# A change to a kernel

A Trainium2 kernel in Tile. Each change is traced through the code before it is run; then its result is given, and at the end why.

## The inputs

From the reference program:

~~~python
D_MODEL = 1024
BATCH = 1
SEQ = 1024
DEPTH = 1
DEC_BATCH = 8
DEC_SEQ = 8
PAST_LEN = 256
PAGE_SIZE = 128
RET_HEADS = 4
RET_DK = 128
RET_DV = 256
RET_QK = RET_HEADS * RET_DK
RET_V = RET_HEADS * RET_DV
RET_CHUNK = 128
ROPE_BASE = 10000.0
POOL_WINDOWS = (2, 4, 8, 16)
POOL_GROUPS = 4
POOL_GDIM = 128
POOL_WIDTH = POOL_GROUPS * POOL_GDIM
POOL_BUF = 15
NSA_HEADS = 8
NSA_KV_HEADS = 2
NSA_GROUP = NSA_HEADS // NSA_KV_HEADS
NSA_DH = 64
NSA_WIDTH = NSA_HEADS * NSA_DH
NSA_KV = NSA_KV_HEADS * NSA_DH
L_CMP = 32
L_SEL = 64
N_SEL = 16
WINDOW = 512
Q_BLOCK = 128
FORCE_SCORE = 1e4
N_BUCKETS = 32
MAX_DIST = 128
EPS = 1e-6
IN_SIZES = (RET_QK, RET_QK, RET_V, RET_V,
            POOL_WIDTH, POOL_WIDTH,
            NSA_WIDTH, NSA_KV, NSA_KV, NSA_KV, NSA_KV, NSA_KV, NSA_KV, 3 * NSA_HEADS, NSA_WIDTH,
            3 * D_MODEL)
D_IN = sum(IN_SIZES)
kernel_name = "hybrid_retention_pool_nsa_decoder_step"
~~~

The reference program's inputs, by name, type and shape:

~~~text
x_prompt: float32 [1, 1024, 1024]
x_sample: float32 [8, 8, 1024]
state_ret: float32 [1, 8, 4, 128, 256]
state_pool: float32 [1, 8, 15, 512]
cache_win: float32 [1, 8, 256, 2, 2, 64]
cache_cmp: float32 [1, 20, 128, 2, 2, 64]
cache_sel: float32 [1, 20, 128, 2, 2, 64]
page_table: int32 [8, 2]
norm_gain: float32 [1, 1024]
w_in: float32 [1, 1024, 8984]
w_pool: float32 [1, 4, 128, 128]
pool_scale: float32 [1, 512]
pe_cmp: float32 [1, 32, 2, 2, 64]
w_ck: float32 [1, 64, 64]
w_cv: float32 [1, 64, 64]
w_br_a: float32 [1, 1024, 1024]
w_br_b: float32 [1, 512, 1024]
w_br_c: float32 [1, 512, 1024]
w_out: float32 [1, 1024, 1024]
rel_bias: float32 [32, 8]
final_gain: float32 [1024]
~~~

## The kernel

This version passes the check below. Parts that the changes do not touch are left out, as marked.

~~~python
import math
from collections import deque
from itertools import chain, islice
from contextlib import ExitStack, contextmanager, nullcontext
import numpy as np
import concourse.bass as bass
import concourse.tile as tile
from concourse import mybir
F32 = mybir.dt.float32
F16 = mybir.dt.float16
BF16 = mybir.dt.bfloat16
I32 = mybir.dt.int32
AF = mybir.ActivationFunctionType
ALU = mybir.AluOpType
PSUM = bass.MemoryType.PSUM
DRAM = bass.MemoryType.DRAM
P = 128
# ... lines 18 to 31 left out
R_PJ, R_SA, R_SB = 3, 3, 2
# ... lines 33 to 59 left out
def shape_constants():
# ... lines 61 to 101 left out
    for g, w in enumerate((2, 4, 8, 16)):
# ... lines 103 to 105 left out
class Kern:
    def __init__(self, ctx, tc, d, stage=99):
        self.tc = tc
        self.nc = tc.nc
        self.d = d
        self.ctx = ctx
        self.stage = stage
        self.n = 0
        self.wq = tc.nc.sync
        self.wn, self.wp3 = {}, None
        self.post = None
        self.marks = {}
    def nm(self, s):
        self.n += 1
        return f"{s}_{self.n}"
    @contextmanager
    def behind(self):
        with ExitStack() as es:
            for x in list(self.marks.values()):
                es.enter_context(self.tc.issue_after(x.ins))
            yield
    def pool(self, es, name, bufs=1, space=None, side=None):
        kw = {"reuse_waits": "tile"}
        if space is not None:
            kw["space"] = space
        if side is not None:
            kw["side"] = side
        return es.enter_context(self.tc.tile_pool(name=name, bufs=bufs, **kw))
    def run(self):
        ctx = self.ctx
        right = ExitStack()
        self.setup(ctx)
        with ExitStack() as es:
            self.kvstore(es)
            with ExitStack() as e1:
                self.phase_kv(e1)
            rp = self.pool(right, "gate", side="right")
            self.ga = rp.tile([P, 8, NG, 2, 32], F16, tag="ga", name="ga", bufs=1)
            self.rp = rp
            self.gc = rp.tile([P, 4, NG, 2, 32], F16, tag="gc", name="gc", bufs=1)
            with ExitStack() as e1:
                sp = self.pool(e1, "attw", bufs=2)
                ps = self.pool(e1, "aps", bufs=1, space=PSUM)
                self.pjb = A_PJ
                self.wq = self.nc.scalar
# ... lines 151 to 158 stand in the diff
                    deque(fill, 0)
                self.eq = self.nc.sync
        with ExitStack() as eo:
            self.smc = self.pool(eo, "smc")
            self.pjb = R_PJ
            with ExitStack() as es:
                self.psb, ppj, psa = [self.pool(es, x, bufs=1, space=PSUM) for x in ("rpsb", "rppj", "rpsa")]
                self.retention(es, ppj, psa, right)
            self.gbp = self.pool(right, "gbp", side="right")
            self.gb = self.gbp.tile([P, 4, NG, 2, 32], F16, tag="gb", name="gb", bufs=1)
            with ExitStack() as es:
                psb, ps, pst = [self.pool(es, x, bufs=1, space=PSUM) for x in ("spsb", "sppj", "spst")]
                sp = self.pool(es, "smp", bufs=1)
                pool = self.pooling(es, ps, pst)
                next(pool)
                with self.behind():
                    self.sample_attention(sp, psb, pst)
                next(pool, None)
                self.out_weights(self.pool(es, "wout"))
        with ExitStack() as es:
            self.output(es)
        right.close()
        if self.post:
            self.post(self)
    def wtile(self, shape, dtype, tag):
        n = self.wn[tag] = self.wn.get(tag, -1) + 1
        if self.wp3 and n % 3 == 2:
            return self.wp3.tile(shape, dtype, tag=tag, name=self.nm(tag), bufs=1)
        return self.wp.tile(shape, dtype, tag=tag, name=self.nm(tag), bufs=2)
    def wsplit(self, hi, lo, raw):
        nc = self.nc
        a = nc.scalar.activation(hi, raw, AF.Copy, scale=WS)
        b = nc.vector.scalar_tensor_tensor(lo, raw, WS, hi, op0=ALU.mult, op1=ALU.subtract)
        return {"ACT": a, "DVE": b}
    def load_c(self, *srcs, out=None):
        nc = self.nc
        raw = self.wtile([P, 1024], F32, "raw")
        o = 0
        for src in srcs:
            n = src.shape[0]
            self.loaded = self.wq.dma_start(raw[:, o:o + n].rearrange("p (k c) -> p k c", c=P),
                                            src.rearrange("(k p) c -> p k c", p=P))
            o += n
# ... lines 202 to 204 left out
    def load_t(self, pool, cols, tag, bufs, out=None, spare=(), between=None):
        nc = self.nc
        n = sum(x[1] for x in cols)
# ... lines 208 to 227 left out
    def load_r(self, pool, h):
        hi, lo = [pool.tile([P, 8, 512], F16, tag="rw" + x, name=self.nm("rw" + x), bufs=2) for x in "hl"]
        w = self.d["w_in"][0]
        for k in range(8):
            raw = self.wtile([P, 1024], F32, "raw")
            r = slice(k * P, k * P + P)
# ... lines 234 to 248 left out
            self.marks["PE"] = nc.tensor.matmul(out, xl, hi[:, k, c0:c0 + n], start=False, stop=(k == 7))
    def cols2(self, out, xh, xl, hi, lo, c0, n):
        nc = self.nc
        n2 = n // 2
        for k in range(8):
            for a, b, c in ((xh, hi, 0), (xh, lo, 1), (xl, hi, 2)):
                for s in range(2):
                    cs = slice(c0 + s * n2, c0 + s * n2 + n2)
# ... lines 257 to 278 left out
        nc, d = self.nc, self.d
        self.cp = self.pool(es, "const")
        self.pp = self.pool(es, "persist")
        self.wp = self.pool(es, "wpipe")
        self.dr = self.pool(es, "scratch", space=DRAM)
        cp = self.cp
        self.ident = cp.tile([P, P], F32, name="ident")
        self.id16 = cp.tile([P, P], F16, name="id16")
        self.a4 = cp.tile([P, 4], F32, name="a4")
        self.half = cp.tile([P, 1], F32, name="half")
        nc.vector.memset(self.half, -0.5)
        self.xh = self.pp.tile([P, 8, NTOK], F16, tag="xh", name="xh", bufs=1)
        self.xl = self.pp.tile([P, 8, NTOK], F16, tag="xl", name="xl", bufs=1)
    def load_x(self, xp, t):
        nc, d = self.nc, self.d
        x = xp.tile([P, 1024], F32, tag="x", name=self.nm("x"), bufs=2)
        src = d["x_sample"].rearrange("b t c -> (b t) c") if t == 8 else d["x_prompt"][0, t * P:(t + 1) * P, :]
        if t == 0:
            nc.sync.dma_start(x[:, :512], src[:, :512])
            nc.sync.dma_start(x[:, 512:], src[:, 512:])
        else:
            nc.sync.dma_start(x[:self.tm(t)], src)
        return x
    def norm_first(self, xp, ps):
        nc, d = self.nc, self.d
        x = self.load_x(xp, 0)
        nc.sync.dma_start(self.ident, d["c_ident"])
        gcol = xp.tile([P, 8], F32, name="gcol", bufs=1)
        nc.sync.dma_start(gcol, d["gain_cols"])
        xs = xp.tile([P, 1024], F32, tag="xs", name=self.nm("xs"), bufs=2)
        ss = xp.tile([P, 2], F32, tag="ss", name=self.nm("ss"), bufs=2)
        nc.scalar.activation(xs[:, :512], x[:, :512], AF.Square, accum_out=ss[:, 0:1])
        nc.vector.tensor_tensor_reduce(out=xs[:, 512:], in0=x[:, 512:], in1=x[:, 512:], scale=1.0, scalar=0.0,
                                       op0=ALU.mult, op1=ALU.add, accum_out=ss[:, 1:2])
        nc.vector.tensor_tensor(ss[:, 0:1], ss[:, 0:1], ss[:, 1:2], op=ALU.add)
        self.rsqrt(ss[:, 1:2], ss[:, 0:1], 1.0 / 1024)
        dg = xp.tile([P, P], F32, name="dg", bufs=1)
        nc.vector.tensor_scalar(dg, self.ident, ss[:, 1:2], None, op0=ALU.mult)
        self.first = []
        for q in range(2):
            tp = ps.tile([P, 4, P], F32, tag="tk", name=self.nm("tp"), bufs=2)
            for k in range(4):
                kk = q * 4 + k
                nc.tensor.matmul(tp[:, k, :], x[:, kk * P:(kk + 1) * P], dg, start=True, stop=True)
# ... lines 323 to 328 stand in the diff
            self.first.append(dict(self.marks))
    def norm_tile(self, xp, ps, gain, t, x=None):
        nc, d = self.nc, self.d
        m = self.tm(t)
        if x is None:
            x = self.load_x(xp, t)
        xs = xp.tile([P, 1024], F32, tag="xs", name=self.nm("xs"), bufs=2)
        ss = xp.tile([P, 2], F32, tag="ss", name=self.nm("ss"), bufs=2)
        nc.scalar.activation(xs[:m], x[:m], AF.Square, accum_out=ss[:m, 0:1])
        self.rsqrt(ss[:m, 1:2], ss[:m, 0:1], 1.0 / 1024)
        nc.vector.scalar_tensor_tensor(xs[:m], x[:m], ss[:m, 1:2], gain[:m], op0=ALU.mult, op1=ALU.mult)
        if t >= N_DMA:
            xd = xp.tile([P, 2, 1024], F16, tag="xd", name=self.nm("xd"), bufs=1)
            nc.scalar.copy(xd[:m, 0], xs[:m])
            nc.vector.tensor_tensor(xd[:m, 1], xs[:m], xd[:m, 0], op=ALU.subtract)
            for a, dst in enumerate((self.xh, self.xl)):
                nc.sync.dma_start_transpose(dst[:, :, t * P:t * P + m], xd[:m, a])
            return
        for q in range(2):
            tp = ps.tile([P, 4, P], F32, tag="tk", name=self.nm("tp"), bufs=2)
            for k in range(4):
                kk = q * 4 + k
                nc.tensor.transpose(tp[:, k, :m], xs[:m, kk * P:(kk + 1) * P], self.ident[:m, :m])
            hi = self.xh[:, q * 4:q * 4 + 4, t * P:t * P + m]
            lo = self.xl[:, q * 4:q * 4 + 4, t * P:t * P + m]
            nc.scalar.copy(hi, tp[:, :, :m])
            nc.vector.tensor_tensor(lo, tp[:, :, :m], hi, op=ALU.subtract)
    def rsqrt(self, out, ss, scale):
        nc = self.nc
        m = out.shape[0]
        nc.vector.tensor_scalar(out, ss, scale, 1e-6, op0=ALU.mult, op1=ALU.add)
        nc.gpsimd.tensor_tensor(out, out, self.half[:m], op=ALU.pow)
    def kvstore(self, es):
        self.ac = self.pool(es, "attc")
        ac = self.ac
        self.vst = ac.tile([P, 8, 2, 2, 2, 64], F16, name="vst")
        self.kcst = ac.tile([P, 2, 2, 32], F16, name="kcst")
        self.vbd = ac.tile([P, 2, 2, 4, 64], F16, name="vbd")
        self.lnb = ac.tile([P, 1], F32, name="lnb")
        self.cfar = ac.tile([P, 8], F32, name="cfar")
        self.gate = ac.tile([P, 8, 24], F32, name="gate")
        self.wmask = ac.tile([P, P], BF16, name="wmask")
        self.idb = ac.tile([P, P], BF16, name="idb")
        ak = self.pool(es, "attk")
        self.kst = ak.tile([P, 8, 1024], F16, name="kst")
        self.qst = ak.tile([P, 8, 1024], F16, name="qst")
        ab = self.pool(es, "attb")
        self.tnear = ab.tile([P, 8, 256], F32, name="tnear")
        self.tcmp = ab.tile([P, 8, 60], F32, name="tcmp")
        pp = self.pp
        self.kns = pp.tile([P, 4, 64], F16, name="kns")
        self.vns = pp.tile([P, 2, 2, 64], F16, name="vns")
        self.qsd = self.dr.tile([P, 2, 8, 64], F16, name="qsd")
        self.gates = pp.tile([P, 4, 3], F32, name="gates")
        self.pm = pp.tile([P, 2], F32, name="pm")
# ... lines 384 to 396 stand in the diff
            nc.sync.dma_start(oh[s], d["c_onehot"][:, s * 512:s * 512 + 512])
        for s in range(4):
            nc.tensor.matmul(pt[32 * s:32 * s + 32], rb, oh[s], start=True, stop=True, tile_position=(0, 32 * s))
        bt = bp.tile([P, 512], F32, name="bt", bufs=1)
        nc.vector.tensor_copy(bt, pt)
        for s in range(4):
            nc.sync.dma_start(self.btab[:, s * 512:s * 512 + 512], bt[32 * s:32 * s + 8])
        wm = bp.tile([P, P], F32, name="wm", bufs=1)
        nc.sync.dma_start(wm, d["c_wmask"])
        nc.vector.tensor_copy(self.wmask, wm)
        with self.behind():
            nc.vector.tensor_copy(self.idb, self.ident)
        nc.vector.memset(self.lnb, LN_PS)
        cf = bp.tile([P, 8], F32, name="cf", bufs=1)
        nc.sync.dma_start(cf, d["rel_bias"][31:32, :].broadcast_to([P, 8]))
        nc.vector.tensor_scalar(self.cfar, cf, 8.0, None, op0=ALU.mult)
        nc.vector.tensor_copy(self.tcmp[:, :, 0:22], self.cfar[:, :, None].to_broadcast([P, 8, 22]))
        nc.vector.memset(self.tcmp[:, :, 32:60], NEG)
        for c in range(4):
            tr = bp.tile([P, 2, 289], F32, tag="tr", name=self.nm("tr"), bufs=1)
            nc.sync.dma_start(tr, self.bt_ap(Y0 - 127 + 2 * c * NY, [[1, P], [NY, 2], [1, 289]]))
            nc.gpsimd.tensor_copy(self.tnear[:, 2 * c:2 * c + 2], tr[:, :, 255::-1])
            nc.gpsimd.tensor_copy(self.tcmp[:, 2 * c:2 * c + 2, 22:32], tr[:, :, 288::-32])
    def cmp_weights(self, bp, ps):
        nc, d = self.nc, self.d
        pe = bp.tile([32, 256], F32, name="pe", bufs=1)
        nc.sync.dma_start(pe, d["pe_cmp"][0].rearrange("l a g d -> l (a g d)"))
        pt = ps.tile([P, 2], F32, tag="cm", name="pmps")
        for a in range(2):
            nc.tensor.matmul(pt[:, a:a + 1], pe[:, a * P:(a + 1) * P], self.a4[:32, 0:1], start=True, stop=True)
        nc.vector.tensor_copy(self.pm, pt)
        for g in range(2):
            for r in range(2):
                nc.sync.dma_start(self.wckd[g * 64:(g + 1) * 64, r, :], d["w_ck"][0])
            nc.sync.dma_start(self.wcvd[g * 64:(g + 1) * 64, :], d["w_cv"][0])
    def bt_ap(self, off, ap):
        b = self.btab[:, :]
        return bass.AP(tensor=b.tensor, offset=b.offset + off, ap=ap)
    def phase_kv(self, es):
        nc, d = self.nc, self.d
        wk = self.pool(es, "kvw")
        kp = self.pool(es, "kvp", bufs=2)
# ... lines 439 to 444 stand in the diff
                x = self.load_x(kp, 1)
                nc.sync.dma_start(gain, d["gain_rows"])
                with self.behind():
                    self.norm_tile(kp, ps, gain, 1, x)
        nq = [wk.tile([P, 8, 512], F16, name="nq" + x) for x in "hl"]
        spare = [x.rearrange("p k c -> p (k c)").bitcast(F32)[:, o:o + 1024] for x in nq for o in (0, 1024)]
        kh, kl = self.load_t(wk, [(C_KV, 792)], "kv", 1, spare=spare, between=between)
        cmt = kp.tile([P, 2, 32], F32, name="cmt", bufs=1)
        nc.sync.dma_start(self.a4, d["c_a4"])
        with self.behind():
            nc.vector.tensor_copy(self.id16, self.ident)
        for n in range(NT + 1):
            if n == 0:
                qh, ql = self.load_t(wk, [(C_NQ, 512)], "nq", 1, out=nq)
            if n + 2 < NT:
                self.norm_tile(kp, ps, gain, TILES[n + 2])
            if n == 0:
                self.cmp_weights(bp, ps)
            if n < NT:
                kvz = self.kv_tile(kp, bp, ps, kh, kl, TILES[n])
            if n:
                self.q_tile(kp, ps, qh, ql, TILES[n - 1])
            if n == NT:
                self.cmp_prompt(kp, ps, cmt)
            if n < NT and TILES[n] < 8:
# ... lines 470 to 480 stand in the diff
                    self.wng = self.load_c(d["w_in"][0][:, C_NG:C_NG + P])
    def cmp_prompt(self, kp, ps, cmt):
        nc = self.nc
# ... lines 484 to 500 stand in the diff
        m = self.tm(t)
        kvz = kp.tile([P, 792], F32, tag="kvz", name=self.nm("kvz"), bufs=2)
        pa = ps.tile([P, 512], F32, tag="pj", name=self.nm("pj"), bufs=3)
        self.proj_t(pa, kh, kl, t, 0, 512)
        self.evac(kvz, 0, pa, 512, m)
        pb = ps.tile([P, 512], F32, tag="pj", name=self.nm("pj"), bufs=3)
        self.proj_t(pb[:, :280], kh, kl, t, 512, 280)
        self.evac(kvz, 512, pb, 280, m)
        rows = slice(t * P, (t + 1) * P)
        if t < 8:
            dst = lambda n, r: od[n][0, 0, r].rearrange("s a g c -> s (a g c)")
            nc.gpsimd.dma_start(dst("o_cmp_p", rows), kvz[:, 0:256])
            nc.gpsimd.dma_start(dst("o_sel_p", rows), kvz[:, 256:512])
            if t >= 4:
                nc.gpsimd.dma_start(dst("o_win_p", slice(t * P - 512, t * P - 384)), kvz[:, 512:768])
        else:
            dst = lambda n: od[n][0].rearrange("b s a g c -> (b s) (a g c)")
            nc.gpsimd.dma_start(dst("o_cmp_s"), kvz[:64, 0:256])
            nc.gpsimd.dma_start(dst("o_sel_s"), kvz[:64, 256:512])
            for b in range(8):
                nc.gpsimd.dma_start(od["o_win_s"][0, b, 256:264].rearrange("s a g c -> s (a g c)"),
                                  kvz[b * 8:b * 8 + 8, 512:768])
        kd = kp.tile([P, 2, 2, 2, 2, 64], F16, tag="kd", name=self.nm("kd"))
        for br in range(2):
            kin = kvz[:m, 256 + 256 * br:384 + 256 * br].rearrange("p (g c) -> p g c", c=64)
            if t < 8:
                kin = kin[:, :, None, :].to_broadcast([m, 2, 2, 64])
                khi, klo = kd[:m, br, :, 0], kd[:m, br, :, 1]
            else:
                khi, klo = kd[:m, br, :, 0, 0], kd[:m, br, :, 0, 1]
            nc.scalar.copy(khi, kin)
            nc.vector.tensor_tensor(klo, kin, khi, op=ALU.subtract)
        tk = None if K_DMA <= t < 8 else ps.tile([P, 8, P], F16, tag="tk", name=self.nm("tk"), bufs=2)
        if tk is None:
            self.marks["SP"] = nc.sync.dma_start_transpose(self.kst[:, :, rows], kd.rearrange("p r g b a c -> p (r g b a c)"))
        elif t < 8:
            for c in range(8):
                nc.tensor.transpose(tk[:, c], kd[:, c // 4, (c // 2) % 2, c % 2].rearrange("p a c -> p (a c)"),
                                    self.id16)
            nc.vector.tensor_copy(self.kst[:, :, rows], tk)
        else:
            for c in range(4):
                nc.tensor.transpose(tk[:, c, :64], kd[:64, c // 2, c % 2, 0].rearrange("p a c -> p (a c)"),
                                    self.id16[:64, :64])
            nc.vector.tensor_copy(self.kns, tk[:, :4, :64])
        if t < 8:
            for br in range(2):
                vin = kvz[:, 384 + 256 * br:512 + 256 * br].rearrange("p (g c) -> p g c", c=64)
                nc.scalar.copy(self.vst[:, t, br, :, 0], vin)
                nc.vector.tensor_tensor(self.vst[:, t, br, :, 1], vin, self.vst[:, t, br, :, 0], op=ALU.subtract)
        else:
            for br in range(2):
                vin = kvz[:64, 384 + 256 * br:512 + 256 * br].rearrange("p (g c) -> p g c", c=64)
                vo = self.vns[br * 64:br * 64 + 64]
                vt = kp.tile([64, 2, 2, 64], F16, tag="vt", name=self.nm("vt"))
                nc.scalar.copy(vt[:, :, 0], vin)
                nc.vector.tensor_tensor(vt[:, :, 1], vin, vt[:, :, 0], op=ALU.subtract)
                nc.vector.tensor_copy(vo, vt)
        ge = kp.tile([P, 24], F32, tag="ge", name=self.nm("ge"))
# ... lines 560 to 563 left out
        else:
            gs = kp.tile([64, 24], F32, name="gs", bufs=1)
# ... lines 566 to 569 left out
            with nc.allow_non_contiguous_dma(reason="gates by (head, token) rows"):
# ... lines 571 to 578 left out
    def cmp_means(self, ps, kvz, cmt, t):
        nc = self.nc
        cmps = ps.tile([P, 2, 4], F32, tag="cm", name=self.nm("cm"))
        for a in range(2):
            nc.tensor.matmul(cmps[:, a, :], kvz[:, a * P:(a + 1) * P], self.a4, start=True, stop=True)
        for a in range(2):
            nc.vector.tensor_scalar(cmt[:, a, 4 * t:4 * t + 4], cmps[:, a, :], self.pm[:, a:a + 1], None, op0=ALU.add)
    def q_tile(self, kp, ps, qh, ql, t):
        nc = self.nc
        m = self.tm(t)
        rows = slice(t * P, (t + 1) * P)
        pq = ps.tile([P, 512], F32, tag="pj", name=self.nm("pj"), bufs=3)
        self.proj_t(pq, qh, ql, t, 0, 512)
        qs = kp.tile([P, 8, 2, 64], F16, tag="qs", name=self.nm("qs"))
# ... lines 593 to 597 left out
        else:
            qz = kp.tile([P, 1024], F32, tag="x", name="qz", bufs=2)[:64, :512]
            self.evac(qz, 0, pq, 512, m)
            qz = qz.rearrange("p (h c) -> p h c", c=64)
            nc.scalar.copy(qs[:64], qz[:, :, None, :].to_broadcast([64, 8, 2, 64]))
            qt = kp.tile([P, 8, 2, 64], F16, tag="qs8", name=self.nm("qs"), bufs=1)
            nc.vector.tensor_tensor(qt[:64, :, 0, :], qz, qs[:64, :, 0, :], op=ALU.subtract)
        if Q_DMA <= t < 8:
            nc.sync.dma_start_transpose(self.qst[:, :, rows], qs.rearrange("p h a c -> p (h a c)"))
# ... lines 607 to 610 left out
        if t < 8:
            nc.scalar.copy(self.qst[:, :, rows], tq)
            return
        qsts = kp.tile([P, 2, 8, 8, 8], F16, name="qsts", bufs=1)
        for h in range(8):
            nc.tensor.transpose(tq[:64, h, 64:], qt[:64, h, 0], self.id16[:64, :64])
        for a, r in ((0, P), (1, 64)):
            nc.scalar.copy(qsts[:r, a].rearrange("p b h t -> p h b t"),
# ... lines 619 to 654 left out
    def head_probs(self, i, r, sc, sp):
        nc = self.nc
        s, nm, l = sc
        ns, nw, np_ = self.cuts(i)
        turned = [None, None]
        for br, c0, d0, c1 in ((1, ns, ns, ns + nw), (0, 0, np_, ns)):
# ... lines 661 to 668 left out
            if w:
# ... lines 670 to 672 left out
                t = sp.tile([P, (10, 2 * max(ND))[br == 0], P], F16, tag=f"pt{br}", name=self.nm("pt"), bufs=NPT)
# ... lines 674 to 676 left out
    def head_values(self, i, g, r, s, turned, o, sp, ps):
# ... lines 678 to 682 left out
        for b0 in range(0, np_, 4):
# ... lines 684 to 689 left out
            nc.scalar.copy(ph[:, :n], tp[:, :n])
# ... lines 691 to 698 left out
    def cmp_attention(self, i, sp, ps):
        nc = self.nc
        rows = slice(i * P, i * P + P)
        s = ps.tile([P, 8, 32], F32, tag="s", name=self.nm("sc"), bufs=A_S)
        for h in range(8):
            for hl in range(2):
                nc.tensor.matmul(s[:, h, :], self.qst[:, h, rows], self.kcst[:, h // 4, hl, :],
# ... lines 706 to 720 left out
        nc.scalar.copy(pc[:, 0], tp)
        nc.vector.tensor_tensor(pc[:, 1], tp, pc[:, 0], op=ALU.subtract)
        o = ps.tile([P, 8, 64], F32, tag="tr", name=self.nm("oc"), bufs=A_TR)
        for g in range(2):
            vb = self.vbd[:, g].rearrange("p a h c -> p a (h c)")
# ... lines 726 to 735 left out
    def head_scores(self, i, g, r, sp, ps):
# ... lines 737 to 745 left out
        s = sp.tile([P, 1664], F32, tag="S", name=self.nm("S"), bufs=3)
# ... lines 747 to 775 left out
        nm = sp.tile([P, 2], F32, tag="nm", name=self.nm("nm"), bufs=4)
# ... lines 777 to 793 left out
    def head_out(self, i, g, ob, sp, ps):
# ... lines 795 to 798 left out
        self.gated(self.gc, slice(2 * g, 2 * g + 2), slice(4 * i, 4 * i + 4), tp, sp)
    def gated(self, dst, js, cs, src, pool, t=None):
# ... lines 801 to 805 left out
        if isinstance(src, list):
            for a in range(nj):
                for q in range(2):
                    cq = slice(32 * q, 32 * q + 32)
# ... lines 810 to 815 left out
        self.marks["ACT"] = nc.scalar.copy(dst[:, js, cs, 0, :], tv)
        self.marks["POOL"] = nc.gpsimd.tensor_tensor(dst[:, js, cs, 1, :], tv, dst[:, js, cs, 0, :], op=ALU.subtract)
    def silu_c(self, sp, dst, c0, ps, first=None):
# ... lines 819 to 823 left out
        for j in range(nj):
# ... lines 825 to 827 left out
            for s0, n in KSEG:
                pj = ps.tile([P, 512], F32, tag="pj", name=self.nm("pj"), bufs=self.pjb)
                for k in range(8):
                    self.proj_c(pj[:, :n], hi, lo, s0, n, range(k, k + 1))
# ... lines 832 to 834 left out
                nc.scalar.activation(th[:, :n], pj[:, :n], AF.Tanh, scale=1.0 / 128)
                o = f[:, j, s0:s0 + n]
                nc.vector.scalar_tensor_tensor(o, th[:, :n], 1.0, pj[:, :n], op0=ALU.add, op1=ALU.mult)
                yield
    def sample_prep(self, rp, ps):
        nc, d, sc = self.nc, self.d, self.smc
        ptab = rp.tile([P, 16], I32, name="ptab", bufs=1)
        pt = d["page_table"]
        nc.sync.dma_start(ptab, bass.AP(tensor=pt.tensor, offset=pt.offset, ap=[[0, P], [1, 16]]))
# ... lines 844 to 854 left out
        with nc.allow_non_contiguous_dma(reason="bias rows by head and token"):
            for b in range(2):
                pr = slice(b * 64, b * 64 + 64)
                nc.sync.dma_start(tr[pr, 0:256], self.bt_ap(Y0 + 1, [[NY, 8], [1, 8], [1, 256]]))
                nc.sync.dma_start(tr[pr, 256:264], self.bt_ap(Y0 - 7, [[NY, 8], [1, 8], [1, 8]]))
                for h in range(8):
                    pr2 = slice(b * 64 + h * 8, b * 64 + h * 8 + 8)
# ... lines 862 to 864 left out
        for b in range(2):
            pr = slice(b * 64, b * 64 + 64)
# ... lines 867 to 873 left out
        for c in range(18):
# ... lines 875 to 877 left out
            if c >= 2:
                raw = raws.pop(c - 2)
                cm = ps.tile([P, 2, 4], F32, tag="sa", name=self.nm("cms"), bufs=R_SA)
                for a in range(2):
                    nc.tensor.matmul(cm[:, a], raw[:, a * P:(a + 1) * P], self.a4, start=True, stop=True)
                for a in range(2):
                    nc.vector.tensor_scalar(cmts[:, a, 4 * c - 8:4 * c - 4], cm[:, a], self.pm[:, a:a + 1], None,
# ... lines 885 to 889 left out
        for g in range(2):
            gr = slice(g * 64, g * 64 + 64)
            kc = ps.tile([P, 64], F32, tag="sa", name=self.nm("kc"), bufs=R_SA)
            nc.tensor.matmul(kc, self.wckd[gr].rearrange("p a c -> p (a c)"), cmts[gr, 0, :], start=True, stop=True)
            nc.scalar.copy(kch[:, g], kc)
            nc.vector.tensor_copy(kcs[:64, g], kch[:64, g])
            nc.vector.tensor_tensor(kcs[64:, g], kc[64:], kch[64:, g], op=ALU.subtract)
            vc = ps.tile([64, 64], F32, tag="sa", name=self.nm("vc"), bufs=R_SA)
            nc.tensor.matmul(vc, cmts[gr, 1, :], self.wcvd[gr], start=True, stop=True)
            nc.scalar.copy(vcs[:, g, 0, :], vc)
            nc.vector.tensor_tensor(vcs[:, g, 1, :], vc, vcs[:, g, 0, :], op=ALU.subtract)
            yield
    def gather(self, out, name, c):
        rows = self.d[name][0].rearrange("n p a g c -> (n p) (a g c)")
        self.nc.gpsimd.indirect_dma_start(out=out, out_offset=None, in_=rows,
# ... lines 905 to 912 left out
    def sample_attention(self, sp, psb, ps):
# ... lines 914 to 919 left out
        for tt in range(4):
# ... lines 921 to 926 left out
            for b in range(2):
                kd = sp.tile([P, 4, 2, 2, 64], F16, tag="skd", name=self.nm("skd"))
                vo = vs[:, b].rearrange("p q r g a c -> p (q r) g a c")
                for c0, o in ((0, kd), (128, vo)):
                    x = raws[b][:, :, :, c0:c0 + 128].rearrange("p q r (g c) -> p (q r) g c", c=64)
                    nc.scalar.copy(o[:, :, :, 0], x)
# ... lines 933 to 936 left out
            for br in range(3):
                for a, kr in ((0, slice(0, P)), (1, slice(0, 64))):
                    fl = dict(start=(a == 0), stop=(a == 1))
                    for b in range(2):
                        for g in range(2):
                            r = slice(32 * (2 * b + g), 32 * (2 * b + g) + 32)
# ... lines 943 to 980 left out
            for dst, src in ((slice(0, 4), ta), (slice(4, 5), tb[:, 0:1])):
                nc.scalar.copy(ph[:, dst], src)
                nc.vector.tensor_tensor(pl[:, dst], src, ph[:, dst], op=ALU.subtract)
            nc.scalar.copy(ph[:64, 5], tb[:64, 1])
            nc.vector.tensor_tensor(pl[:64, 5], tb[:64, 1], ph[:64, 5], op=ALU.subtract)
            o = psb.tile([P, 2, 64], F32, tag="sb", name=self.nm("so"), bufs=2)
            for b in range(2):
                for g in range(2):
                    r = slice(32 * (2 * b + g), 32 * (2 * b + g) + 32)
# ... lines 990 to 1003 left out
            for b in range(2):
                c0 = (2 * tt + b) * 8
                for par in range(2):
                    pr = slice(par * 64, par * 64 + 64)
# ... lines 1008 to 1010 left out
        nc.scalar.copy(self.gc[:, :, 32:, 0, :], gt)
        nc.vector.tensor_tensor(self.gc[:, :, 32:, 1, :], gt, self.gc[:, :, 32:, 0, :], op=ALU.subtract)
    def retention(self, es, ps, psa, right):
# ... lines 1014 to 1016 left out
        rp = self.pool(es, "rp", bufs=2)
# ... lines 1018 to 1039 left out
        qm = rc.tile([P, 8, 32], F32, name="qm")
        nc.vector.memset(qm, 0.0)
        am = rc.tile([64, 2, P], F16, name="amp")
        nc.vector.memset(am, 0.0)
        env = (rope, mt, mts, rv, c2, seq16, qm, am, lg)
        steps = [(h, t) for h in range(4) for t in (0, 1, 2, 3, 8, 4, 5, 6, 7)]
        prep = self.sample_prep(rp, psa)
        live = []
        for n in range(len(steps) + NSTAGE):
            z = None
            if n < len(steps):
                h, t = steps[n]
                z = ps.tile([P, 512], F32, tag="pj", name=self.nm("z"), bufs=self.pjb)
                self.proj_t(z, *w[h], t, 0, 512)
                if t == 2 and h < 3:
                    with self.behind():
                        w[h + 1] = self.load_r(rw, h + 1)
            for x in reversed(live):
                next(x, None)
            if z is not None:
                live.append(self.ret_tile(rp, psa, h, t, z, env))
            if n > 5:
                with self.behind():
                    next(prep, None)
            if n == len(steps) - 2:
                with self.behind():
                    self.raw0 = [self.sample_rows(self.smc, b) for b in range(2)]
        deque(self.early_gates(rp, ps, range(N_FILL, N_EARLY)), 0)
        self.wpu = {g: self.load_c(self.d["w_in"][0][:, C_PU + g * P:C_PU + g * P + P]) for g in POOL_ORDER[:2]}
    def early_gates(self, sp, ps, units):
        nc = self.nc
        load = lambda e: self.load_c(self.d["w_in"][0][:, C_MG + e * P:C_MG + (e + 1) * P])
        nxt = load(units[0])
        for e in units:
            hi, lo = nxt
            if e < units[-1]:
                nxt = load(e + 1)
            for s0, n in KSEG:
                pj = ps.tile([P, 512], F32, tag="pj", name=self.nm("eg"), bufs=self.pjb)
                for k in range(8):
                    self.proj_c(pj[:, :n], hi, lo, s0, n, range(k, k + 1))
                    if k < 7:
                        yield
                th = sp.tile([P, 384], F32, tag="th", name=self.nm("th"), bufs=1)
# ... lines 1084 to 1096 stand in the diff
                for a, x, y in T_SUMS:
                    nc.vector.tensor_tensor(f[:, a], f[:, x], f[:, y], op=ALU.subtract)
                nc.scalar.copy(o[:, :, 0], f)
                nc.vector.tensor_tensor(o[:, :, 1], f, o[:, :, 0], op=ALU.subtract)
                nc.sync.dma_start(self.txd[:, :, :, k, c0:c0 + 272], o)
                yield
    def ga_at(self, j):
        return self.ga, j
    def ret_tile(self, rp, ps, h, t, z, env):
        nc = self.nc
        rope, mt, mts, rv, c2, seq16, qm, amp, lg = env
        m = self.tm(t)
        k = 1 if t == 8 else 0
        if t == 0:
            for rows, ts, kk in ((P, slice(0, 4), 0), (P, slice(4, 8), 0), (64, slice(8, 9), 1)):
                nc.scalar.activation(rope[:rows, 1, ts], rope[:rows, 0, ts], AF.Copy, scale=rv[:rows, kk, 1, h:h + 1])
        zq = z[:m, 0:256].rearrange("p (a c) -> p a c", c=P)
        rot = rp.tile([P, 2, P], F32, tag="rot", name=self.nm("rot"), bufs=1)
        r2 = rp.tile([P, 2, P], F32, tag="r2", name=self.nm("r2"), bufs=1)
        pairs = lambda x: x.rearrange("p a (c t) -> p a c t", t=2)
        nc.vector.tensor_tensor(rot[:m], zq, rope[:m, :, t, 0, :], op=ALU.mult)
        nc.vector.tensor_tensor(pairs(r2[:m]), pairs(zq)[:, :, :, ::-1], pairs(rope[:m, :, t, 1, :]), op=ALU.mult)
        self.marks["DVE"] = nc.vector.tensor_tensor(rot[:m], rot[:m], r2[:m], op=ALU.add)
        vh = rp.tile([P, 256], F16, tag="vh", name=self.nm("vh"), bufs=3)
        vl = rp.tile([P, 256], F16, tag="vl", name=self.nm("vl"), bufs=3)
        if t < 8:
            nc.scalar.activation(vh, z[:, 256:], AF.Copy, scale=IWS)
            nc.vector.scalar_tensor_tensor(vl, z[:, 256:], IWS, vh, op0=ALU.mult, op1=ALU.subtract)
        else:
            v32 = rp.tile([P, 384], F32, tag="th", name=self.nm("v32"), bufs=1)[:64, :256]
            nc.scalar.activation(v32, z[64:, :256], AF.Copy, scale=IWS)
            nc.scalar.copy(vh[:64], v32)
            nc.vector.tensor_tensor(vl[:64], v32, vh[:64], op=ALU.subtract)
        rh = rp.tile([P, 4, P], F16, tag="rh", name=self.nm("rh"), bufs=4)
        self.marks["ACT"] = nc.scalar.copy(rh[:m, 0:2], rot[:m])
        self.marks["POOL"] = nc.gpsimd.tensor_tensor(rh[:m, 2:4], rot[:m], rh[:m, 0:2], op=ALU.subtract)
        qt = rp.tile([P, 4, P], F16, tag="qt", name=self.nm("qt"), bufs=3)
        self.marks["SP"] = nc.sync.dma_start_transpose(qt[:, :, :m], rh[:m].rearrange("p a c -> p (a c)"))
        qh, ql = qt[:, 0:2], qt[:, 2:4]
        kh, kl = rh[:, 1], rh[:, 3]
        s0 = [self.ret_load(rp, h, c) for c in range(4)] if t == 8 else None
        yield
        at = ps.tile([P, P], F32, tag="sa", name=self.nm("at"), bufs=R_SA)
# ... lines 1140 to 1143 left out
        if t < 8:
            ah = rp.tile([P, P], F16, tag="ah", name=self.nm("ah"))
            al = rp.tile([P, P], F16, tag="al", name=self.nm("al"))
            nc.scalar.copy(ah, am)
            nc.vector.tensor_tensor(al, am, ah, op=ALU.subtract)
        else:
            ah, al = amp[:, 0], amp[:, 1]
            av = am[:64, :64].rearrange("p (f j t) -> p j f t", j=4, t=8)
            nc.scalar.copy(self.padded(ah), av)
# ... lines 1153 to 1169 left out
        nc.scalar.copy(ob, o)
# ... lines 1171 to 1184 left out
    def ret_out(self, rp, h, t, to):
# ... lines 1186 to 1192 left out
        self.gated(ga, slice(j, j + 2), slice(4 * t, 4 * t + self.tm(t) // 32), src, rp, out)
# ... lines 1194 to 1198 left out
    def ret_state(self, rp, pu, h, t, state, k, v, gd):
        nc = self.nc
        self.mm3(pu, k, v, True, True)
        s = rp.tile([P, 256], F32, tag="S", name=self.nm("S"))
# ... lines 1203 to 1206 left out
        if t == 7:
            out = rp.tile([P, 256], F32, tag="S", name=self.nm("So"))
# ... lines 1209 to 1213 left out
        nc.scalar.copy(sh, s)
# ... lines 1215 to 1220 left out
    def ret_sample(self, rp, ps, h, o, qm, qh, ql, k, v, seq16, g8, states):
# ... lines 1222 to 1225 left out
        for f in range(2):
            r = slice(32 * f, 32 * f + 32)
            km = rp.tile([96, 4, P], F16, tag="km", name=self.nm("km"))
            vm = rp.tile([96, 256], F16, tag="vm", name=self.nm("vm"))
            for i, (a, b) in enumerate(((0, 0), (1, 0), (0, 1))):
                ri = slice(32 * i, 32 * i + 32)
                nc.vector.tensor_tensor(km[ri], k[a][r, None, :].to_broadcast([32, 4, P]),
                                        seq16[r, :, None].to_broadcast([32, 4, P]), op=ALU.mult)
                nc.scalar.copy(vm[ri], v[b][r])
# ... lines 1235 to 1245 left out
    def pooling(self, es, ps, pst):
        nc, d = self.nc, self.d
        bp = self.pool(es, "plc")
        wp = self.pool(es, "plw", bufs=2)
        wpl = bp.tile([P, 4, P], F32, name="wpl")
        nc.sync.dma_start(wpl, d["w_pool"][0].rearrange("g c e -> c g e"))
        psc = bp.tile([P, 4], F32, name="psc")
# ... lines 1253 to 1255 left out
        pcnt = bp.tile([P, 4, 16], F32, name="pcnt")
        nc.sync.dma_start(pcnt, d["c_pcnt"])
        sb = bp.tile([120, 512], F32, name="sb")
        nc.sync.dma_start(sb, d["state_pool"][0].rearrange("b s c -> (b s) c"))
        op = bp.tile([15, 512], F32, name="op")
        os_ = bp.tile([120, 512], F32, name="os")
# ... lines 1262 to 1271 left out
    def pool_sums(self, g, wp, ps, pst, pcnt, sb, op, os_):
# ... lines 1273 to 1278 left out
        for s0, n in KSEG:
            pj = ps.tile([P, 512], F32, tag="pj", name=self.nm("pj"), bufs=3)
            self.proj_c(pj[:, :n], hi, lo, s0, n)
            m = min(n, 1024 - s0)
            nc.scalar.activation(ue[:, 16 + s0:16 + s0 + m], pj[:, :m], AF.Copy, scale=IWS)
            if m < n:
                nc.scalar.activation(us[:, :, 15:23], pj[:, m:n].rearrange("p (b t) -> p b t", t=8), AF.Copy,
# ... lines 1286 to 1314 left out
    def pool_gate(self, g, wp, ps, pst, wpl, psc, dd):
        nc, d = self.nc, self.d
        hi, lo = self.load_c(d["w_in"][0][:, C_PG + g * P:C_PG + g * P + P])
        for s0, n in KSEG:
            pj = ps.tile([P, 512], F32, tag="pj", name=self.nm("pj"), bufs=3)
            self.proj_c(pj[:, :n], hi, lo, s0, n)
            th = wp.tile([P, 384], F32, tag="th", name=self.nm("th"), bufs=1)
            nc.scalar.activation(th[:, :n], pj[:, :n], AF.Tanh, scale=1.0 / 128)
            nc.vector.scalar_tensor_tensor(th[:, :n], th[:, :n], 1.0, pj[:, :n], op0=ALU.add, op1=ALU.mult)
# ... lines 1324 to 1327 left out
            cs = slice(s0 // 32, (s0 + n) // 32)
            tv = th[:, :n].rearrange("p (s c) -> p s c", c=32)
            nc.scalar.copy(self.gb[:, g, cs, 0, :], tv)
            nc.vector.tensor_tensor(self.gb[:, g, cs, 1, :], tv, self.gb[:, g, cs, 0, :], op=ALU.subtract)
    def load_pair(self, wq, src, c0, c1, queue=None, block=None, rooms=None):
# ... lines 1333 to 1335 left out
        for i, c in enumerate((c0, c1)):
# ... lines 1337 to 1344 left out
        s1, s2 = [wq.tile([P, 512], F32, tag="ws", name=self.nm("ws"), bufs=2)[:, :n] for _ in range(2)]
# ... lines 1346 to 1365 left out
    def store_pair(self, wq, i, c0, c1, raw):
        q = self.nc.scalar
        block = lambda: self.quarter(wq)[:, :512].bitcast(F16).rearrange("p (a c) -> p a c", a=2)
        for n, (_, t) in enumerate(self.load_pair(wq, self.d["w_br_a"][0], c0, c1, q, block, raw)):
            q.dma_start(self.wad[:, i, n], t.rearrange("p a k c -> p a (k c)"))
    def stored_pair(self, wq, i):
        for n, x in enumerate(("11", "12", "S2", "S1", "S3", "S4", "22")):
# ... lines 1373 to 1388 left out
    def strassen(self, ps, A, B, tgt, done, between):
# ... lines 1390 to 1407 left out
        for b, (c0, n) in zip(prod("11", "11"), HSEG):
            nc.scalar.copy(c21[:, c0:c0 + n], b)
# ... lines 1410 to 1421 left out
    def right_sums(self, wk, blk, kh, new):
        nc = self.nc
        def make():
            for k in range(kh):
                for c0, n in HSEG:
                    f = [x[:, o:o + n] for x in (self.quarter(wk), self.quarter(wk)) for o in (0, n)]
                    v = [x.rearrange("p (s c) -> p s c", c=32) for x in f]
                    bl = [blk(kk, t, c0, n) for kk, t in ((k, 0), (k, 1), (k + kh, 1), (k + kh, 0))]
# ... lines 1430 to 1433 left out
                    nc.scalar.copy(bl[1][0], v[0])
                    nc.vector.tensor_tensor(bl[1][1], v[0], bl[1][0], op=ALU.subtract)
                    for i, x in ((1, "T3"), (2, "T2"), (3, "T4")):
                        h, l = [new[x][:, a, k, c0:c0 + n] for a in range(2)]
                        nc.scalar.copy(h, f[i])
# ... lines 1439 to 1442 left out
    def factors(blk, kh, new):
        def factor(name, k, c0, n):
            if name in new:
                return [new[name][:, a, k, c0:c0 + n] for a in range(2)]
            kk, t = {"11": (0, 0), "T1": (0, 1), "21": (kh, 0), "22": (kh, 1)}[name]
            return blk(kk + k, t, c0, n)
# ... lines 1449 to 1456 left out
    def branch(self, ps, wb, src, ks, s0, n):
        nc = self.nc
        pb = ps.tile([P, 512], F32, tag="pg", name=self.nm("pb"), bufs=8)
        cs = slice(s0 // 32, (s0 + n) // 32)
        for q, k in enumerate(ks):
# ... lines 1462 to 1467 left out
    def output(self, es):
        nc, d = self.nc, self.d
        mp = self.pool(es, "mrg")
        ps = self.pool(es, "ops", bufs=1, space=PSUM)
# ... lines 1472 to 1476 left out
        with ExitStack() as e:
# ... lines 1478 to 1481 left out
            for a, x in enumerate(xs):
# ... lines 1483 to 1500 left out
            for p in pairs:
# ... lines 1502 to 1509 left out
                for i, j in enumerate(p):
                    for s0, n in ((0, 352), (352, 192), (544, 352), (896, 192)):
                        pb = self.branch(ps, wb, lambda q: (self.gb, q), range(4 * i, 4 * i + 4), s0, n)
                        t, c0 = divmod(s0, H)
                        nc.scalar.copy(acc[:, j, t, c0:c0 + n], pb)
            for gi, (_, _, p) in enumerate(jobs[:8]):
# ... lines 1516 to 1519 left out
                if gi >= 4:
                    wb = self.load_c(*[d["w_br_c"][0][:, j * P:j * P + P] for j in p],
                                     out=[self.wblock(wk).rearrange("p a (k c) -> p (a k) c", c=P) for _ in range(2)])
# ... lines 1523 to 1556 left out
            for p in pairs:
                pr = self.quarters(wk)
                q = {k: pr[k[0]][k[1]][:, :512] for k in ((0, 0), (0, 1), (1, 1), (1, 0))}
                def done(u, t):
# ... lines 1561 to 1565 left out
                    c = slice(512 if (u, t) == (0, 1) else 0, H)
# ... lines 1567 to 1584 left out
    def out_rows(self, ps, wk, mm, sx, wo, tb):
# ... lines 1586 to 1593 left out
        for j in range(4):
            b = {}
            for i, k in enumerate((j, j + 4)):
# ... lines 1597 to 1605 left out
        def rows(c0, n, prompt, sample):
# ... lines 1607 to 1610 left out
        tiles = [((0, c, P),) for c in range(0, 512, P)] + [((1, c, P),) for c in range(0, 512, P)]
        rest = ((0, 512, 32), (1, 512, 32))
        for parts in tiles + [rest]:
            w, o = [], 0
            for t, c0, n in parts:
                for (p0, k, x), (_, _, y) in zip(rows(t * H + c0, n, d["x_prompt"][0], xsamp),
                                                 rows(t * H + c0, n, d["o_y_p"][0], ysamp)):
                    w.append((slice(o + p0, o + p0 + k), x, y))
# ... lines 1619 to 1621 left out
        def take(parts, x):
            for pr, src, _ in where[parts]:
# ... lines 1624 to 1631 left out
        def prod(a, b, c, cq=slice(0, 512)):
# ... lines 1633 to 1642 left out
        def finish(parts, x, y, st, m, nq, scaled=None):
# ... lines 1644 to 1647 left out
            for q in (1, 0) if scaled else (0, 1):
                cq = slice(q * 512, q * 512 + 512)
# ... lines 1650 to 1653 left out
                for pr, _, yr in where[parts]:
# ... lines 1655 to 1658 left out
        def remainder():
            x, st = take(rest, xrest)
            y, m = result(), 64
            for q in range(2):
# ... lines 1663 to 1673 left out
                cq = slice(512 * q, 512 * q + 512)
# ... lines 1675 to 1681 left out
        for i, c in enumerate(order):
# ... lines 1683 to 1692 left out
        for i, c in enumerate(order):
# ... lines 1694 to 1714 left out
            for q, (c0, n) in enumerate(cuts):
                o = a1[:, c0:c0 + n]
                plus(o, prod("22", "T4", c, slice(c0, c0 + n)), o)
# ... lines 1718 to 1730 left out
def kernel(**inputs):
# ... lines 1732 to 1746 left out
    return tuple(np.asarray(r.results[0][name]) for name, _ in OUTS)
~~~

## The check

Each version is built for the chip and then run in the instruction-level simulator with its race detector on. The run must end, and the outputs must be finite and agree with the reference within bounds. A version can fail by a data race, a semaphore race, a deadlock, NaN or inf, wrong values, a read of memory that it has not written, or a refusal by the build. The simulator fills memory that was never written with NaN and refuses most reads of bytes that still belong to an earlier tile. Tile gives a tile its slot at its first write; tiles of one tag take their slots in the order in which the code first writes them, while other ready work may be reordered; a deadlock over slots is found when the kernel is built. The race detector takes semaphore waits and drains, with what follows from them, as order. Queue order serves between TensorE's matmuls and transposes, except in the row-tile case below; on another engine it does not order a compute instruction's write after an earlier compute instruction's read, whatever the distance. It also counts as data races, when nothing orders them, two engines on one PSUM bank and 32-partition quadrant, reads included; two matmuls from different row tiles of one tiling mode into one bank and quadrant; and two Pool instructions in which different Q7 cores both read or both write the same 16 partitions, the cores being counted from each operand's start partition. A wait on an engine's compute instruction covers its earlier compute instructions. Most reads of SBUF or PSUM bytes last written under another tensor's name are refused, padding included.

## Change 1, to the kernel above

~~~diff
--- before.py
+++ after.py
@@ -151,8 +151,12 @@
                 self.eq = self.nc.scalar
                 self.egd = self.dr.tile([8, P, NTOK], F32, name="egd")
                 self.cgd = self.dr.tile([8, P, NTOK], F32, name="cgd")
+                score = lambda: sp.tile([P, 1664], F32, tag="S", name=self.nm("sum"), bufs=3)
+                self.sums_room = lambda: (score()[:, :1088].rearrange("p (i c) -> p i c", i=4),
+                                          score()[:, :1088].bitcast(F16).rearrange("p (i a c) -> p i a c", i=4, a=2))
                 with self.behind():
                     deque(self.silu_c(sp, self.gc, C_NG, ps, self.wng), 0)
+                    deque(self.sums, 0)
                 fill = chain(self.silu_c(sp, self.ga, C_RG, ps), self.early_gates(sp, ps, range(N_FILL)))
                 self.prompt_attention(sp, ps, fill)
                 with self.tc.issue_after(self.after.ins):
@@ -323,6 +327,8 @@
             for k in range(4):
                 kk = q * 4 + k
                 self.marks["ACT"] = nc.scalar.activation(self.xh[:, kk, :P], tp[:, k], AF.Copy, scale=gcol[:, kk:kk + 1])
+            for k in range(4):
+                kk = q * 4 + k
                 self.marks["DVE"] = nc.vector.scalar_tensor_tensor(
                     self.xl[:, kk, :P], tp[:, k], gcol[:, kk:kk + 1], self.xh[:, kk, :P],
                     op0=ALU.mult, op1=ALU.subtract)
@@ -384,13 +390,12 @@
         self.wckd = pp.tile([P, 2, 64], F32, name="wckd")
         self.wcvd = pp.tile([P, 64], F32, name="wcvd")
         self.btab = self.dr.tile([8, NY], F32, name="btab")
-    def bias_tables(self, bp, ps):
+    def bias_tables(self, bp, pt):
         nc, d = self.nc, self.d
         rb = bp.tile([33, 32], F32, name="rb", bufs=1)
         nc.vector.memset(rb, 0.0)
         nc.vector.memset(rb[32:33, :], NEG)
         nc.sync.dma_start(rb[:32, :8], d["rel_bias"])
-        pt = ps.tile([P, 512], F32, tag="pj", name="btp", bufs=3)
         oh = []
         for s in range(4):
             oh.append(bp.tile([33, 512], F32, tag="oh", name=self.nm("oh"), bufs=4))
@@ -439,6 +444,7 @@
         bp = self.pool(es, "bp", bufs=2, side="right")
         ps = self.pool(es, "kps", bufs=1, space=PSUM)
         gain = kp.tile([P, 1024], F32, name="gain", bufs=1)
+        btp = ps.tile([P, 512], F32, name="btp")
         self.norm_first(kp, ps)
         def between(k):
             if k == 3:
@@ -470,11 +476,13 @@
                 with self.tc.issue_after(self.marks["PE"].ins):
                     self.cmp_means(ps, kvz, cmt, TILES[n])
             if n == 3:
-                self.bias_tables(bp, ps)
+                self.bias_tables(bp, btp)
             if n == 4:
-                sums = self.input_sums(kp)
+                self.sums_room = lambda: (kp.tile([P, 4, 272], F32, tag="rsf", name=self.nm("rsf"), bufs=1),
+                                          kp.tile([P, 4, 2, 272], F16, tag="rso", name=self.nm("rso")))
+                sums = self.sums = self.input_sums()
             with self.behind():
-                for _ in range((0, 0, 0, 0, 1, 2, 2, 2, 1, 0)[n]):
+                for _ in range((0, 0, 0, 0, 1, 2, 2, 0, 0, 0)[n]):
                     next(sums)
             if n == 7:
                 with self.behind():
@@ -484,17 +492,18 @@
         nc.vector.memset(self.vbd, 0.0)
         cmr = kp.tile([P, 4, 32], F32, name="cmr", bufs=1)
         nc.vector.tensor_copy(cmr, cmt[:, 1:2, :].to_broadcast([P, 4, 32]))
-        for g in range(2):
+        for g, tag in enumerate(("kc", "cm")):
             gr = slice(g * 64, g * 64 + 64)
-            kc = ps.tile([P, 32], F32, tag="kc", name=self.nm("kc"), bufs=2)
+            cc = ps.tile([P, 96], F32, tag=tag, name=self.nm("kc"), bufs=1)
+            kc, vc = cc[:, :32], cc[:, 32:]
             nc.tensor.matmul(kc, self.wckd[gr].rearrange("p a c -> p (a c)"), cmt[gr, 0, :], start=True, stop=True)
+            nc.tensor.matmul(vc, cmr[gr].rearrange("p a c -> p (a c)"), self.wcvd[gr], start=True, stop=True)
+            rows = [slice(r * 32, r * 32 + 32) for r in range(4)]
             nc.scalar.copy(self.kcst[:, g, 0, :], kc)
+            for r, rr in enumerate(rows):
+                nc.scalar.copy(self.vbd[rr, g, 0, r, :], vc[rr])
             nc.vector.tensor_tensor(self.kcst[:, g, 1, :], kc, self.kcst[:, g, 0, :], op=ALU.subtract)
-            vc = ps.tile([P, 64], F32, tag="kc", name=self.nm("vc"), bufs=2)
-            nc.tensor.matmul(vc, cmr[gr].rearrange("p a c -> p (a c)"), self.wcvd[gr], start=True, stop=True)
-            for r in range(4):
-                rr = slice(r * 32, r * 32 + 32)
-                nc.scalar.copy(self.vbd[rr, g, 0, r, :], vc[rr])
+            for r, rr in enumerate(rows):
                 nc.vector.tensor_tensor(self.vbd[rr, g, 1, r, :], vc[rr], self.vbd[rr, g, 0, r, :], op=ALU.subtract)
     def kv_tile(self, kp, bp, ps, kh, kl, t):
         nc, od = self.nc, self.d
@@ -1084,13 +1093,12 @@
                 nc.scalar.activation(th[:, :n], pj[:, :n], AF.Tanh, scale=1.0 / 128)
                 self.eq.dma_start(self.egd[e, :, s0:s0 + n], th[:, :n])
                 yield
-    def input_sums(self, rp):
+    def input_sums(self):
         nc = self.nc
         self.txd = self.dr.tile([P, 4, 2, 4, 544], F16, name="txd")
         for c0 in (0, 272):
             for k in range(4):
-                f = rp.tile([P, 4, 272], F32, tag="rsf", name=self.nm("rsf"), bufs=1)
-                o = rp.tile([P, 4, 2, 272], F16, tag="rso", name=self.nm("rso"))
+                f, o = self.sums_room()
                 for i, (kk, t) in enumerate(((k, 0), (k, 1), (k + 4, 1), (k + 4, 0))):
                     c = slice(t * 544 + c0, t * 544 + c0 + 272)
                     nc.vector.tensor_tensor(f[:, i], self.xh[:, kk, c], self.xl[:, kk, c], op=ALU.add)
~~~

### Trace

1. The hunks, in order.
- `run`: `sums_room` is rebound to two views of tiles of tag "S" in `sp` (bufs=3, `[P, 1664]` F32); `deque(self.sums, 0)` drains the generator after `silu_c`.
- `norm_first`: the ACT and DVE loops over `k` are split; touches `tp` (tag "tk"), `xh`, `xl`, `marks`.
- `bias_tables`: takes `pt` from the caller instead of a "pj" tile.
- `phase_kv`: new PSUM tile `btp` in `kps`, with its own tag.
- `phase_kv` loop: `sums_room` uses "rsf" and "rso" in `kp`; the schedule becomes `(0,0,0,0,1,2,2,0,0,0)`.
- `cmp_prompt`: `kc` and `vc` are columns of one tile `cc [P, 96]`, tags "kc" and "cm", bufs=1; both matmuls come first, then ACT, then DVE.
- `input_sums`: takes `f, o` from `self.sums_room()`.

2. Do the banks of `kps` still fit in 8? Before: "pj" 3, "tk" 2, "cm" 1 (pool bufs=1), "kc" 2, total 8. After: "pj" 3, "tk" 2, "cm" 1, "kc" 1, `btp` 1, total 8. Each `tk` shape is 2048 B (`[P,4,P]` F32, `[P,8,P]` F16), `btp` is 512×4 = 2048 B, `cc` is 384 B, padded to a bank. The tag of `tq` in `q_tile` is left out; the old total of 8 leaves no bank for a further tag. "cm" has bufs=1 at all three call sites. The count closes at 8.

3. `norm_first`: can DVE overlap ACT on the bank of `tp`? For q=0, ACT writes `xh[:, 0..3, :P]` from `tp[:, 0..3]`, then DVE with kk=0 reads `tp[:, 0]` and `xh[:, 0, :P]`. The data edge alone would cover only ACT kk=0. Tile serializes same-bank pairs of two engines within one tensor, and `tp` is one tensor in one bank, so DVE kk=0 follows ACT kk=3. For q=1, kk=4..7 repeat this on the second "tk" slot. `marks` end on the last ACT and last DVE instruction as before.

4. `bias_tables`: four matmuls write `pt[32*s:32*s+32]` with `tile_position=(0, 32*s)`, `start=True`; one row position, four quadrants, all 128×512 written before `tensor_copy(bt, pt)`. `btp` is first written at n=3 and has a bank that no other tag uses. Removing it from "pj" shifts that rotation by one slot and removes one release wait; the remaining "pj" tiles keep their own.

5. `cmp_prompt`, g=0: `cc` tag "kc", `gr` = 0:64. The `kc` matmul has lhsT `wckd[0:64]` (64×128), rhs `cmt[0:64, 0, :]` (64×32), out columns 0:32. The `vc` matmul has lhsT `cmr[0:64]` (64×128), rhs `wcvd[0:64]` (64×64), out columns 32:96. Are two writes into one bank a conflict? Both take operands from partition 0, the same row tile, so queue order serves. Does the second `start=True` destroy `kc`? The Trainium skill, "PSUM — Partial Sum Buffer", states that the first-matmul flag clears the written bits of the bank and leaves the data; `kc` is a finished single matmul and nothing accumulates onto it later. It stays readable.

6. g=1: `gr` = 64:128, the other row tile. The same skill page warns that different row tiles must not write one bank together. Tag "cm" puts this `cc` in a different bank from the "kc" tile, which closes that pair. The earlier users of the "cm" slot are `pmps` and `cmps`; the last, from `cmp_means` at n < NT, is released after the DVE `tensor_scalar` that reads `cmps`, which waits on its matmuls. `cc` gets the slot on that release, and `cmp_prompt` runs at n == NT, later in the code, so no cycle forms.

7. Readers of `cc`: ACT copies `kc` (all quadrants) and `vc[rr]` for r=0..3; then DVE reads `kc` and `vc[rr]`. All are within one tensor and one bank, so the serialization of step 3 applies; ACT's read of `kc` follows the `vc` matmul. Each DVE subtract reads the `kcst` or `vbd` half written above it by ACT. `vc[rr]` and `vbd[rr]` start at the same partition, and each instruction has one PSUM input.

8. Generator count: `input_sums` yields 2×4 = 8 times. Old schedule 1+2+2+2+1 = 8; new schedule 1+2+2 = 5, covering c0=0, k=0..3 and c0=272, k=0. The drain resumes after the fifth `yield` and runs c0=272, k=1,2,3. Could it allocate from the closed pool `kp`? `f, o = self.sums_room()` looks the attribute up on each trip, and `run` rebinds it before the drain. `txd` is allocated once, in the pool `dr`, which stays open. All 8 DMAs into `txd[:, :, :, k, c0:c0+272]` are still issued. The trips that ran at n=7 and n=8 now run later, after every write of `xh` and `xl` in `phase_kv`, whose columns reach 544+272+272 = 1088.

9. View shapes: `f` is 1088 F32 = 4×272. `o` is 1088 F32 bitcast to 2176 F16 = 4×2×272, 4352 B of the 6656 B row. `f[:, 0..3]` are all written by the adds before `T_SUMS`, the copy and the subtract read them. `o[:, :, 0]` and `o[:, :, 1]` together cover the whole view that `dma_start(self.txd[...], o)` reads, in runs of 544 B, under the tile's own name. A bitcast view of a tile is an ordinary access pattern with element-aligned starts.

10. Slots of "S", three of them, six new tiles in first-write order: f1, o1, f2, o2, f3, o3. f1, o1, f2 take the free slots. o2 needs f1, released after `tensor_tensor(o[:, :, 1], f, ...)` of trip 1. f3 and o3 need slots that o1 and f2 can supply: o1 is released by the DMA of trip 1, which depends only on trip 1, and f2 by the subtract that writes `o2[:, :, 1]`, which needs only o2's slot. The tiles of `head_scores` follow and wait for o2, f3, o3; none of those depends on attention. Shape and bufs match `head_scores`, so SBUF does not grow. `behind()` edges point to instructions traced earlier; whether `silu_c` updates `marks` is in left-out lines, and such edges would still point backward.

11. Weighing: banks total 8, the slot rotation has no cycle, every new read has a writer under the same name, and all 8 sums are produced. The riskiest new access is the pair of row tiles in `cmp_prompt` with `kc` and `vc` packed in one bank; `for g, tag in enumerate(("kc", "cm"))` gives each row tile its own bank, and the ACT and DVE reads share one tensor. The forecast is a pass.

Verdict before the run: it passes the check (chance of passing: 82 in 100).

### Result

The version passed the check.

## Why change 1 passed

A near version failed with a data race:

~~~text
PsumBankConflict: PSUM bank conflict (core 0): PE WRITE(kc_154_1578) and the earlier PE WRITE(kc_154_1578) both use PSUM bank 7, partitions 0-31, and nothing orders them: the earlier instruction is PE instruction #1576 and engine PE is only synchronized with PE instructions through #1494. PSUM collision: two Tensor Engine matmuls from different row tiles (stationary operands at SBUF partitions 0 and 64, tiling mode 64x128) write the same PSUM bank quadrant (partitions 0-127 and 0-127) without ordering. The PE array runs different row tiles of one tiling mode concurrently; on trn2 this is NRT error 1004 (PSUM_COLLISION) at 4 or more fp32 columns per matmul and silently wrong sums at 1-2 colum [cut]
~~~

From that version to this one:

~~~diff
--- before.py
+++ after.py
@@ -493,19 +493,17 @@
         cmr = kp.tile([P, 4, 32], F32, name="cmr", bufs=1)
         nc.vector.tensor_copy(cmr, cmt[:, 1:2, :].to_broadcast([P, 4, 32]))
-        cc = ps.tile([P, 2, 96], F32, tag="kc", name=self.nm("kc"), bufs=1)
-        for g in range(2):
+        for g, tag in enumerate(("kc", "cm")):
             gr = slice(g * 64, g * 64 + 64)
-            nc.tensor.matmul(cc[:, g, :32], self.wckd[gr].rearrange("p a c -> p (a c)"), cmt[gr, 0, :], start=True,
-                             stop=True)
-            nc.tensor.matmul(cc[:, g, 32:], cmr[gr].rearrange("p a c -> p (a c)"), self.wcvd[gr], start=True, stop=True)
-        kc, vc = cc[:, :, :32], cc[:, :, 32:]
-        nc.scalar.copy(self.kcst[:, :, 0, :], kc)
-        for r in range(4):
-            rr = slice(r * 32, r * 32 + 32)
-            nc.scalar.copy(self.vbd[rr, :, 0, r, :], vc[rr])
-        nc.vector.tensor_tensor(self.kcst[:, :, 1, :], kc, self.kcst[:, :, 0, :], op=ALU.subtract)
-        for r in range(4):
-            rr = slice(r * 32, r * 32 + 32)
-            nc.vector.tensor_tensor(self.vbd[rr, :, 1, r, :], vc[rr], self.vbd[rr, :, 0, r, :], op=ALU.subtract)
+            cc = ps.tile([P, 96], F32, tag=tag, name=self.nm("kc"), bufs=1)
+            kc, vc = cc[:, :32], cc[:, 32:]
+            nc.tensor.matmul(kc, self.wckd[gr].rearrange("p a c -> p (a c)"), cmt[gr, 0, :], start=True, stop=True)
+            nc.tensor.matmul(vc, cmr[gr].rearrange("p a c -> p (a c)"), self.wcvd[gr], start=True, stop=True)
+            rows = [slice(r * 32, r * 32 + 32) for r in range(4)]
+            nc.scalar.copy(self.kcst[:, g, 0, :], kc)
+            for r, rr in enumerate(rows):
+                nc.scalar.copy(self.vbd[rr, g, 0, r, :], vc[rr])
+            nc.vector.tensor_tensor(self.kcst[:, g, 1, :], kc, self.kcst[:, g, 0, :], op=ALU.subtract)
+            for r, rr in enumerate(rows):
+                nc.vector.tensor_tensor(self.vbd[rr, g, 1, r, :], vc[rr], self.vbd[rr, g, 0, r, :], op=ALU.subtract)
     def kv_tile(self, kp, bp, ps, kh, kl, t):
         nc, od = self.nc, self.d
~~~

The weakest place is `cmp_prompt`. Its matmuls for g=0 take stationary operands from partitions 0:64 and those for g=1 from 64:128, which are two row tiles. The deciding rule is that two row tiles of one tiling mode may not write one PSUM bank and quadrant without order, and queue order does not supply it. The message states this, and the Trainium skill, "PSUM — Partial Sum Buffer", agrees.

The near version allocated `cc = ps.tile([P, 2, 96], F32, tag="kc", ...)`, 768 B in one bank. `cc[:, 0]` and `cc[:, 1]` both span partitions 0-127. The message names `kc_154_1578` for both writes, bank 7, operands at partitions 0 and 64. The pair is likely the last g=0 matmul (#1576) and the first g=1 matmul.

`for g, tag in enumerate(("kc", "cm"))` gives each group a bank of its own. The two matmuls inside one `cc` share `gr`, so queue order serves. The "cm" slot is handed over only after the DVE read of the last `cmps`. The banks total 3+2+1+1+1 = 8.

In the earlier kernel the groups shared the two "kc" slots, but each reuse waited for the readers of the previous tile. The run settles the simulator's check only.

On a chip. No chip run of this version is shown, and a pass in the simulator leaves that open.

The trace in hindsight. Step 6 decided it: it found the two row tiles and closed them on the tag "cm", the fault that the near version's run shows. 

Step 2 rested on left-out lines for the tag of `tq`. Steps 9 and 10 rested on the unprinted `T_SUMS` and on parts of `silu_c`. Steps 3 and 7 relied on Tile ordering two engines within one tensor's bank.

The pass settles, for the simulator, the 8 banks, that ordering, the rotation of six tiles through three "S" slots, and the 5+3 split of the sums.

To carry over. When a change packs matmul outputs into fewer PSUM tiles, check the start partition of each matmul's stationary operand. Writes from different row tiles of one tiling mode may not share a bank and quadrant without a wait or an explicit drain between them; writes from one row tile may share a bank in queue order.
